# A change to a kernel

A Trainium2 kernel in Tile. Each change is traced through the code before it is run; then its result is given, and at the end why.

## The inputs

From the reference program:

~~~python
D_MODEL = 1024
BATCH = 1
SEQ = 2048
DEPTH = 1
D_MIX = D_MODEL
D_A = D_MIX // 2
D_B = D_MIX - D_A
CHUNK = 128
H_A = 4
HD_A = D_A // H_A
H_B = 4
HD_B = D_B // H_B
CONV_W = 31
D_FF = 4 * D_MODEL
IN_COLS = 2 * D_A + 2 * D_B
EPS = 1e-6
kernel_name = "hybrid_sgu_conformer_conv_block"
_drawn_inputs = setup_inputs
def setup_inputs(seed: int = 0) -> dict:
    key = jax.random.key(seed)
    ks = jax.random.split(key, 20)
    f32 = jnp.float32
    nrm = lambda k, shape, scale: jax.random.normal(k, shape, f32) * scale
    return {
        "x": jax.random.normal(ks[0], (BATCH, SEQ, D_MODEL), f32),
        "norm1_g": 1.0 + nrm(ks[1], (DEPTH, D_MODEL), 0.05),
        "w_in": nrm(ks[2], (DEPTH, D_MODEL, IN_COLS), D_MODEL ** -0.5),
        "sgu_ln_g": 1.0 + nrm(ks[3], (DEPTH, D_A), 0.05),
        "sgu_ln_b": nrm(ks[4], (DEPTH, D_A), 0.02),
        "sgu_w": nrm(ks[5], (DEPTH, H_A, CHUNK, CHUNK), CHUNK ** -0.5),
        "sgu_b": 1.0 + nrm(ks[6], (DEPTH, H_A, CHUNK), 0.1),
        "conv_w": nrm(ks[7], (DEPTH, CONV_W, D_B), CONV_W ** -0.5),
        "conv_b": nrm(ks[8], (DEPTH, D_B), 0.02),
        "conv_ln_g": 1.0 + nrm(ks[9], (DEPTH, D_B), 0.05),
        "conv_ln_b": nrm(ks[10], (DEPTH, D_B), 0.02),
        "w_out": nrm(ks[11], (DEPTH, D_MIX, D_MODEL), D_MIX ** -0.5),
        "norm2_g": 1.0 + nrm(ks[12], (DEPTH, D_MODEL), 0.05),
        "w_ff1": nrm(ks[13], (DEPTH, D_MODEL, D_FF), D_MODEL ** -0.5),
        "w_ff2": nrm(ks[14], (DEPTH, D_FF, D_MODEL), D_FF ** -0.5),
        "final_g": 1.0 + nrm(ks[15], (D_MODEL,), 0.05),
    }
def setup_inputs(seed=0):
    import zlib
    import numpy as np
    out = dict(_drawn_inputs(seed))
    spreads = {}
    factors = {'sgu_ln_g': 4.247,
     'sgu_ln_b': 24.792,
     'conv_b': 4.045,
     'conv_ln_b': 7.055,
     'conv_ln_g': 3.636,
     'sgu_b': 2.922}
    for name, (base, spread) in spreads.items():
        noise = np.random.default_rng([zlib.crc32(name.encode()), seed]).standard_normal(out[name].shape)
        drawn = base * np.exp(spread * noise) if base else spread * noise
        out[name] = __import__('jax').numpy.asarray(drawn.astype(out[name].dtype))
    for name, factor in factors.items():
        out[name] = (out[name] * factor).astype(out[name].dtype)
    return out
~~~

## The kernel

This version passes the check below.

~~~python
from contextlib import ExitStack
from itertools import chain
import concourse.bass as bass
import concourse.tile as tile
from concourse import mybir
from concourse.masks import make_identity
from concourse._compat import with_exitstack
F32 = mybir.dt.float32
F32R = mybir.dt.float32r
BF16 = mybir.dt.bfloat16
AF = mybir.ActivationFunctionType
ALU = mybir.AluOpType
P = 128
D = 1024
S = 2048
NB = 4
TB = 512
KD = D // P
NF = 32
TAPS = 31
HALO = TAPS - 1
EPS = 1e-6
V_G1, V_G2, V_LNG, V_LNB, V_CB, V_CG, V_CBE = 0, 8, 16, 20, 24, 28, 32
V_FG = 36
V_CW = 44
NV = V_CW + 4 * TAPS
SLOTS = 42
G_SLOTS = 7
T_SLOTS = 10
AHEAD = 3
LAG = 1.5
W2_PACE = (0.3, 0.2, 0.65, 0.5)
SLACK = 2.0
ORDER = (1, 5, 6, 2, 7, 3, 4)
ORDER2 = (1, 2, 5, 6, 7, 3, 4)
GPS_LEAD = [5.0]
class Clock:
    def __init__(self):
        self.time = 0.0
class Clocked:
    def __init__(self, engine, cost, clock=None):
        self.engine, self.cost, self.clock = engine, cost, clock or Clock()
    @property
    def time(self):
        return self.clock.time
    @time.setter
    def time(self, t):
        self.clock.time = t
    def __getattr__(self, name):
        op = getattr(self.engine, name)
        def call(out, *args, **kwargs):
            n = 1
            for d in out.shape[1:]:
                n *= d
            self.time += self.cost(n)
            return op(out, *args, **kwargs)
        return call
@with_exitstack
def hybrid_block_kernel(
    ctx: ExitStack,
    tc: tile.TileContext,
    x: bass.AP,
    xt: bass.AP,
    w_ct: bass.AP,
    w_v: bass.AP,
    w_o: bass.AP,
    w_1: bass.AP,
    w_2: bass.AP,
    sgu_wt: bass.AP,
    sgu_b: bass.AP,
    vecs: bass.AP,
    out: bass.AP,
):
    nc = tc.nc
    dve = Clocked(nc.vector, lambda n: 0.35 if n <= 128 else 0.17 + n / 960.0)
    dcv = Clocked(nc.vector, lambda n: 0.26 + n / 960.0, dve.clock)
    dsb = Clocked(nc.vector, lambda n: 0.22 + n / 512.0 if n <= 512 else n / 640.0, dve.clock)
    gps = Clocked(nc.gpsimd, lambda n: 0.35 + n / 488.0)
    pe = Clocked(nc.tensor, lambda n: 0.0135 + n / 2400.0)
    pe4 = Clocked(nc.tensor, lambda n: 0.0135 + n / 600.0, pe.clock)
    const = ctx.enter_context(tc.tile_pool(name="const", bufs=1))
    small = ctx.enter_context(tc.tile_pool(name="small", bufs=4))
    dram = ctx.enter_context(tc.tile_pool(name="dram", bufs=1, space=bass.MemoryType.DRAM))
    def pool(stack, name, bufs, psum=False):
        return stack.enter_context(tc.tile_pool(
            name=name, bufs=bufs, reuse_waits="tile",
            space=bass.MemoryType.PSUM if psum else bass.MemoryType.SB))
    slots = pool(ctx, "slots", SLOTS)
    gpool = pool(ctx, "gpool", G_SLOTS)
    t2 = pool(ctx, "t2", T_SLOTS)
    wsum = pool(ctx, "wsum", 6)
    banks = {}
    early = ctx.enter_context(ExitStack())
    banks["mm"] = pool(early, "ps_mm", 5, True)
    banks["cv"] = pool(early, "ps_cv", 1, True)
    banks["tp"] = pool(early, "ps_tp", 2, True)
    p_d = dram.tile([2, 4, P, 2, TB], F32, name="p_d")
    x1_d = dram.tile([NB, 4, P, 1024], F32, name="x1_d")
    f_d = [dram.tile([8, 4, P, 2, TB], F32, name=f"f_d{i}") for i in range(2)]
    w2_d = dram.tile([8, 7, 2, P, 2, 512], F32, name="w2_d")
    w1_d = dram.tile([2, 7, P, 2, 512], F32, name="w1_d")
    def slot(name, dtype=F32):
        return slots.tile([P, 1024], dtype, tag="s", name=name)
    def slot2(name):
        return slots.tile([P, 2, 512], F32R, tag="s", name=name)
    def tmp(name, dtype=F32):
        return t2.tile([P, 512], dtype, tag="tmp", name=name)
    def bank(kind, name):
        return banks[kind].tile([P, 512], F32, tag=kind, name=name)
    def mm_tile(name):
        return bank("mm", name)
    def tp_tile(name):
        return bank("tp", name)
    def tiny(name, n=4):
        return small.tile([P, n], F32, tag=f"{name}{n}", name=name)
    def act_pair(name):
        return slot(f"{name}_hi", F32R), slot(f"{name}_lo", F32R)
    def split(src, hi, lo):
        nc.scalar.copy(hi, src)
        rest(src, hi, lo)
    def rest(src, hi, lo):
        n = src.shape[1]
        for e in (gps, dsb):
            e.time = max(e.time, pe.time - 8.0)
        e = gps if gps.time < max(pe.time + GPS_LEAD[0], dsb.time - 2.0) else dsb
        e.tensor_tensor(lo, src, hi.bitcast(F32), op=ALU.subtract)
    def split2(src, name):
        o = slot2(name)
        split(src, o[:, 0, :], o[:, 1, :])
        return o
    def halves(pair):
        return [(pair[0][:, a * 512:a * 512 + 512], pair[1][:, a * 512:a * 512 + 512])
                for a in range(2)]
    def mm3(ps, lhs, rhs, start, stop):
        (lh, ll), (rh, rl) = lhs, rhs
        for n, (a, b) in enumerate(((lh, rh), (lh, rl), (ll, rh))):
            pe.matmul(ps, a, b, start=start and n == 0, stop=stop and n == 2,
                      skip_group_check=True)
    def blk(hl, k):
        sl = slice(k * P, k * P + P)
        return hl[0][:, sl], hl[1][:, sl]
    def col_ap(c):
        return w_ct[c].rearrange("p k c -> p (k c)")
    stage_weights = {
        "g": [col_ap(c) for j in range(4) for c in (12 + j, 8 + j)],
        "v": [w_v[kp].rearrange("p a c -> p (a c)") for kp in range(4)]
        + [col_ap(j) for j in range(4)],
        "o": [w_o[n, a] for n in range(4) for a in range(2)],
    }
    stream = [ap for stage in "vgvgvgovgooo" for ap in stage_weights[stage]]
    raws, loaded = [], []
    taken = [0]
    def load_w(n):
        while len(raws) < min(n, len(stream)):
            raw = slot("raw")
            nc.sync.dma_start(raw, stream[len(raws)])
            raws.append(raw)
    def prefetch(n):
        while len(loaded) < min(n, len(stream)):
            load_w(len(loaded) + 1)
            hi, lo = act_pair("w")
            split(raws[len(loaded)], hi, lo)
            loaded.append((hi, lo))
            load_w(len(loaded) + 1)
    def next_w(ahead=AHEAD):
        prefetch(taken[0] + 1 + ahead)
        taken[0] += 1
        return loaded[taken[0] - 1]
    vec = const.tile([P, NV], F32, name="vec")
    nc.sync.dma_start(vec, vecs)
    ident = const.tile([P, P], F32, name="ident")
    make_identity(nc, ident)
    ones = const.tile([P, P], F32, name="ones")
    nc.vector.memset(ones, 1.0)
    nhalf = const.tile([P, 1], F32, name="nhalf")
    nc.vector.memset(nhalf, -0.5)
    wt = const.tile([P, 4, P], F32, name="wt")
    cbias = const.tile([P, 4, P], F32, name="cbias")
    def v(off, j):
        return vec[:, off + j:off + j + 1]
    def rsqrt(dst, src, mul):
        n = dst.shape[1]
        ve = tiny("ve")
        dve.tensor_scalar(ve[:, :n], src, mul, EPS, op0=ALU.mult, op1=ALU.add)
        nc.gpsimd.tensor_tensor(dst, ve[:, :n], nhalf.to_broadcast([P, n]), op=ALU.pow)
    def centre(mv, rs):
        rsqrt(rs, mv[:, :, 1], 1.0)
        nb = tiny("nb")
        dve.scalar_tensor_tensor(nb, mv[:, :, 0], -1.0, rs, op0=ALU.mult, op1=ALU.mult)
        return nb
    waiting, chains, tails = [], [], []
    def conv_chain(j, g, dst):
        acc = bank("cv", "acc")
        c = None
        for k in range(TAPS):
            cw = V_CW + j * TAPS + k
            w = vec[:, cw:cw + 1]
            if k == 0:
                dcv.tensor_scalar(acc, g[:, 0:TB], w, v(V_CB, j), op0=ALU.mult, op1=ALU.add)
            else:
                if k == TAPS - 1:
                    c = tmp("c")
                dcv.scalar_tensor_tensor(
                    acc if c is None else c, g[:, k:k + TB], w, acc, op0=ALU.mult, op1=ALU.add)
            yield
        tails.append([dve.time + LAG, conv_tail(j, c, dst)])
    def conv_tail(j, c, dst):
        pt = tp_tile("ct")
        st = small.tile([P, 4, 6], F32, tag="st", name="st")
        mv = small.tile([P, 4, 2], F32, tag="mv", name="mv")
        rs = tiny("rs")
        for i in range(4):
            pe4.transpose(pt[:, i * P:(i + 1) * P], c[:, i * P:(i + 1) * P], ident)
        for i in range(4):
            dve.bn_stats(st[:, i, :], pt[:, i * P:(i + 1) * P])
        for i in range(4):
            dve.bn_aggr(mv[:, i, :], st[:, i, :])
        nb = centre(mv, rs)
        yield dve.time + 2 * LAG
        for i in range(4):
            nc.scalar.activation(
                c[:, i * P:(i + 1) * P], pt[:, i * P:(i + 1) * P], AF.Identity,
                scale=rs[:, i:i + 1], bias=nb[:, i:i + 1])
        yield dve.time + LAG
        pb = tp_tile("cb")
        for i in range(4):
            pe4.transpose(pb[:, i * P:(i + 1) * P], c[:, i * P:(i + 1) * P], ident)
        y = dst.place(4 + j, "y")
        nc.scalar.activation(y, pb, AF.Silu, scale=v(V_CG, j), bias=v(V_CBE, j))
        dst.done(4 + j)
        yield None
    def background():
        for t in list(tails):
            if pe.time >= t[0]:
                t[0] = next(t[1])
                if t[0] is None:
                    tails.remove(t)
        while dve.time < pe.time - SLACK:
            while len(chains) < 1 and waiting:
                chains.append(waiting.pop(0))
            if not chains:
                dve.time = max(dve.time, pe.time - SLACK)
                return
            ch = chains.pop(0)
            if next(ch, 0) != 0:
                chains.append(ch)
    class Parts:
        def __init__(self, b):
            self.b, self.at, self.pairs, self.ready = b, [None] * KD, [None] * 4, set()
        def claim(self, *pairs):
            for p in pairs:
                if self.pairs[p] is None:
                    self.pairs[p] = slot("part")
                    for a in range(2):
                        self.at[2 * p + a] = self.pairs[p][:, a * 512:a * 512 + 512]
        def place(self, k, name):
            if self.b < 2:
                self.claim(k // 2)
            else:
                self.at[k] = tmp(name)
            return self.at[k]
        def done(self, k):
            self.ready.add(k)
            if self.b >= 2:
                nc.sync.dma_start(p_d[self.b - 2, k // 2, :, k % 2, :], self.at[k])
        def reload(self):
            for p in range(4):
                while not {2 * p, 2 * p + 1} <= self.ready:
                    yield
                self.claim(p)
                nc.sync.dma_start(
                    self.pairs[p].rearrange("p (a t) -> p a t", a=2), p_d[self.b - 2, p])
                yield
    h = [[] for _ in range(NB)]
    parts = [Parts(b) for b in range(NB)]
    mix = [[] for _ in range(NB)]
    xr = [[] for _ in range(NB)]
    acc = [[] for _ in range(NB)]
    xt1 = [[] for _ in range(NB)]
    r2 = [const.tile([P, 4], F32, name=f"r2_{b}") for b in range(NB)]
    queue = []
    def tick(n=2):
        while n and queue:
            if next(queue[0], 0) == 0:
                queue.pop(0)
            else:
                n -= 1
        background()
    slow = []
    def stage_tick():
        put_off()
        if slow and next(slow[0], 0) == 0:
            slow.pop(0)
        tick()
    def drain(left=0):
        while len(queue) > left:
            if next(queue[0], 0) == 0:
                queue.pop(0)
            elif waiting or chains or tails:
                pe.time += 0.1
                background()
    def norm1(b, r):
        ss = tiny("ss")
        xin = []
        def load(i):
            xin.append(slot("xin"))
            nc.sync.dma_start(xin[i], x[(4 * b + i) * P:(4 * b + i + 1) * P, :])
        load(0)
        for i in range(4):
            if i < 3:
                load(i + 1)
            yield
            junk = t2.tile([P, 1024], BF16, tag="tmp", name="junk")
            nc.scalar.activation(junk, xin[i], AF.Square, accum_out=ss[:, i:i + 1])
        rsqrt(r, ss, 1.0 / D)
    def spread(r, ps):
        dg = tmp("dg")
        n = r.shape[1]
        dsb.tensor_tensor(
            dg.rearrange("p (n t) -> p n t", t=P)[:, :n, :],
            ident.unsqueeze(1).to_broadcast([P, n, P]),
            r.unsqueeze(2).to_broadcast([P, n, P]), op=ALU.mult)
        yield
        pe4.matmul(ps, ones, dg[:, :n * P], start=True, stop=True)
    def make_h(b, h):
        r = tiny("r1")
        yield from norm1(b, r)
        yield
        ps = tp_tile("rbc")
        yield from spread(r, ps)
        hf = []
        def load(k):
            hf.append(tmp("hf"))
            nc.sync.dma_start(hf[k], xt[b, k // 2, :, k % 2, :])
        load(0)
        for k in range(KD):
            if k < KD - 1:
                load(k + 1)
            yield
            if k % 2 == 0:
                pair = halves(act_pair("h"))
            dve.scalar_tensor_tensor(
                hf[k], hf[k], v(V_G1, k), ps, op0=ALU.mult, op1=ALU.mult)
            split(hf[k], *pair[k % 2])
            h.append(pair[k % 2])
    def split_mix(src, mix):
        pair = None
        for k in range(KD):
            if k % 2 == 0:
                pair = halves(act_pair("m"))
            while k not in src.ready:
                yield
            split(src.at[k], *pair[k % 2])
            mix.append(pair[k % 2])
            yield
    def load_resid(b, kp):
        t = slot("xr")
        nc.sync.dma_start(t, xt[b, kp].rearrange("p a t -> p (a t)"))
        xt1[b].append(t)
        xr[b] += [t[:, 0:512], t[:, 512:1024]]
    def load_resids(b):
        for kp in range(4):
            load_resid(b, kp)
            yield
    def square_add(acc, src, last=False):
        sq = tmp("sq")[:, :src.shape[1]]
        nc.scalar.activation(sq, src, AF.Square)
        if not acc or last:
            acc.append(sq)
        else:
            gps.tensor_tensor(acc[0], acc[0], sq, op=ALU.add)
    def feature_sums(acc, n):
        pc = tp_tile("ssum")
        for i in range(n):
            for k, sq in enumerate(acc):
                pe4.matmul(pc[:, i:i + 1], sq[:, i * P:(i + 1) * P], ones[:, 0:1],
                           start=k == 0, stop=k == len(acc) - 1)
        return pc[:, :n]
    def columns(h, name):
        w = next_w()
        ps = mm_tile(name)
        for k in range(KD):
            mm3(ps, blk(w, k), h[k], k == 0, k == KD - 1)
        return ps
    halo = [None] * 4
    def stage_g(b, h, dst, late, r_rows=None):
        if b < 2:
            dst.claim(2, 3)
        for j in range(4):
            pg = columns(h, "pg")
            sg = tmp("sg")
            if r_rows is None:
                nc.scalar.activation(sg, pg, AF.Sigmoid)
            else:
                dve.tensor_tensor(sg, pg, r_rows, op=ALU.mult)
                nc.scalar.activation(sg, sg, AF.Sigmoid)
                nc.gpsimd.tensor_tensor(sg, sg, r_rows, op=ALU.mult)
            if late:
                late.pop()()
            stage_tick()
            pv = columns(h, "pv")
            g = gpool.tile([P, HALO + TB], F32, tag="g", name="g")
            if b == 0:
                nc.gpsimd.memset(g[:, :HALO], 0.0)
            else:
                nc.gpsimd.tensor_copy(g[:, :HALO], halo[j])
            dve.tensor_tensor(g[:, HALO:], pv, sg, op=ALU.mult)
            if b < NB - 1:
                halo[j] = small.tile([P, HALO], F32, tag="halo", name="halo", bufs=5)
                nc.gpsimd.tensor_copy(halo[j], g[:, TB:])
            waiting.append(conv_chain(j, g, dst))
            stage_tick()
    def stage_v(b, h, dst, r=None):
        ps = [mm_tile("pvv") for _ in range(4)]
        for kp in range(4):
            w = halves(next_w())
            for i in range(4):
                for a in range(2):
                    k = 2 * kp + a
                    mm3(ps[i], blk(h[k], i), w[a], k == 0, k == KD - 1)
            stage_tick()
        mv = small.tile([P, 4, 2], F32, tag="mv", name="vmv")
        rs = tiny("rs")
        gv = []
        for i in range(4):
            gv.append(tmp("gv"))
            nc.scalar.activation(
                gv[i], ps[i], AF.Gelu, scale=1.0 if r is None else r[:, i:i + 1])
            st = small.tile([P, 6], F32, tag="vst", name="vst")
            dve.bn_stats(st, gv[i])
            dve.bn_aggr(mv[:, i, :], st)
        nb = centre(mv, rs)
        r_rows = None
        if r is not None:
            pr = tp_tile("rbc")
            for _ in spread(r, pr):
                pass
            r_rows = slot("r_rows")[:, :512]
            dve.tensor_copy(r_rows, pr)
        def gate(j, u):
            pm = tp_tile("sgu")
            for i in range(4):
                pe4.matmul(
                    pm[:, i * P:(i + 1) * P], gv[i][:, j * P:(j + 1) * P], wt[:, j, :],
                    start=True, stop=True)
            pm3 = pm.rearrange("p (c t) -> p c t", t=P)
            dve.scalar_tensor_tensor(
                pm3, pm3, v(V_LNG, j), cbias[:, j:j + 1, :].to_broadcast([P, 4, P]),
                op0=ALU.mult, op1=ALU.add)
            dve.tensor_tensor(u, pm, u, op=ALU.mult)
            dst.done(j)
        late = []
        for j in range(4):
            pu = columns(h, "pu")
            u = dst.place(j, "u")
            if r_rows is not None:
                dve.tensor_tensor(u, pu, r_rows, op=ALU.mult)
            nc.scalar.activation(u, pu if r_rows is None else u, AF.Gelu)
            if j == 0:
                for i in range(4):
                    nc.scalar.activation(
                        gv[i], gv[i], AF.Identity, scale=rs[:, i:i + 1], bias=nb[:, i:i + 1])
            else:
                gate(*late.pop())
            late.append((j, u))
            stage_tick()
        return [lambda: gate(*late.pop())], r_rows
    due = []
    def later(n, f):
        due.append([n, f])
    def beat():
        put_off()
        background()
    def put_off():
        now = []
        for d in due:
            d[0] -= 1
            if d[0] <= 0:
                now.append(d)
        for d in now:
            due.remove(d)
            d[1]()
    def w_hi():
        load_w(len(loaded) + 1)
        hi, lo = act_pair("w")
        nc.scalar.copy(hi, raws[len(loaded)])
        loaded.append((hi, lo))
    def w_lo(n):
        rest(raws[n], *loaded[n])
    def row_scale(b):
        r = r2[b]
        def spread_out():
            ps = tp_tile("rbc")
            g = spread(r, ps)
            next(g)
            def product():
                next(g, 0)
                later(1, lambda: nc.scalar.copy(r_rows[b // 2][:, b % 2, :], ps))
            later(1, product)
        def sums():
            ps = feature_sums(acc[b], 4)
            later(1, lambda: rsqrt(r, ps, 1.0 / D))
            later(3, spread_out)
        return sums
    r_rows = {}
    def stage_o(b, at):
        if b % 2 == 0:
            r_rows[b // 2] = slot("rr").rearrange("p (a t) -> p a t", a=2)
        def evict(d, ps):
            def square():
                square_add(acc[b], xr[b][d], d == KD - 1)
                if d == KD - 1:
                    later(2, row_scale(b))
            def go():
                dve.tensor_tensor(xr[b][d], ps, xr[b][d], op=ALU.add)
                later(1, square)
                if d % 2:
                    later(1, lambda: nc.sync.dma_start(x1_d[b, d // 2], xt1[b][d // 2]))
                at(d)
            return go
        first = taken[0]
        for d in range(KD):
            taken[0] += 1
            ps = mm_tile("po")
            for half in range(2):
                while len(loaded) <= first + d:
                    w_hi()
                    w_lo(len(loaded) - 1)
                w = loaded[first + d]
                for k in range(4 * half, 4 * half + 4):
                    mm3(ps, blk(w, (0, 4, 1, 5, 2, 6, 3, 7)[k]), mix[b][k], k == 0, k == KD - 1)
                n = first + d + 2
                if half == 0:
                    load_w(min(n + 2, first + KD))
                    while len(loaded) <= min(n, first + KD - 1):
                        later(2, lambda k=len(loaded): w_lo(k))
                        w_hi()
                beat()
                if half:
                    later(1, evict(d, ps))
                at((d, half))
    xk = []
    for kp in range(4):
        load_w(min(kp + 1, 2))
        xk.append(slot("xk"))
        nc.sync.dma_start(xk[kp], xt[0, kp].rearrange("p a t -> p (a t)"))
    r0 = tiny("r1")
    stats = norm1(0, r0)
    next(stats)
    nc.sync.dma_start(wt, sgu_wt.rearrange("h s t -> s h t"))
    nc.sync.dma_start(cbias, sgu_b.unsqueeze(0).to_broadcast([P, 4, P]))
    nc.gpsimd.affine_select(
        out=wt, in_=wt, pattern=[[0, 4], [1, P]], compare_op=ALU.is_ge, fill=0.0,
        base=0, channel_multiplier=-1)
    for kp in range(4):
        prefetch(kp + 1)
        for a, hl in enumerate(halves(act_pair("h"))):
            xa = xk[kp][:, a * 512:a * 512 + 512]
            g1 = v(V_G1, 2 * kp + a)
            nc.scalar.activation(hl[0], xa, AF.Copy, scale=g1)
            dve.scalar_tensor_tensor(
                hl[1], xa, g1, hl[0].bitcast(F32), op0=ALU.mult, op1=ALU.subtract)
            h[0].append(hl)
    queue.append(stats)
    def make_cbias():
        for j in range(4):
            ps = tp_tile("rowsum")
            pe4.matmul(ps[:, :P], ones, wt[:, j, :], start=True, stop=True)
            dve.scalar_tensor_tensor(
                cbias[:, j, :], ps[:, :P], v(V_LNB, j), cbias[:, j, :], op0=ALU.mult, op1=ALU.add)
            yield
    def first_units():
        for m in range(2):
            raw = [slot("wraw"), slot("wraw")]
            for a in range(2):
                nc.sync.dma_start(raw[a], w_1[m, a])
            (r11, r12), (r21, r22) = [(t[:, :512], t[:, 512:]) for t in raw]
            s1, s2 = [wsum.tile([P, 512], F32, tag="ws", name="ws") for _ in range(2)]
            for i in ORDER:
                yield
                out, x, y, op = {
                    5: (s1, r21, r22, ALU.add), 6: (s2, s1, r11, ALU.subtract),
                    7: (r21, r21, r11, ALU.subtract), 3: (s1, r12, s2, ALU.subtract),
                }.get(i, [{1: r11, 2: r12, 4: r22}.get(i), None, None, None])
                if op is not None:
                    gps.tensor_tensor(out, x, y, op=op)
                o = split2(out, "w1o")
                nc.sync.dma_start(w1_d[m, i - 1], o.bitcast(F32))
    queue.append(make_cbias())
    late, rows0 = stage_v(0, h[0], parts[0], r0)
    queue.append(make_h(1, h[1]))
    stage_g(0, h[0], parts[0], late, rows0)
    drain()
    late, _ = stage_v(1, h[1], parts[1])
    queue.append(make_h(2, h[2]))
    slow.append(first_units())
    stage_g(1, h[1], parts[1], late)
    drain()
    late, _ = stage_v(2, h[2], parts[2])
    queue.append(split_mix(parts[0], mix[0]))
    queue.append(load_resids(0))
    stage_g(2, h[2], parts[2], late)
    drain()
    queue.append(make_h(3, h[3]))
    with tc.manual_schedule():
        stage_o(0, lambda d: tick(1))
    drain()
    late, _ = stage_v(3, h[3], parts[3])
    queue.append(split_mix(parts[1], mix[1]))
    queue.append(load_resids(1))
    stage_g(3, h[3], parts[3], late)
    drain()
    BANK = {1: ("y", True), 2: ("x", True), 5: ("z", True), 6: ("y", False), 7: ("y", False),
            3: ("z", False), 4: ("y", False)}
    INTO = {1: (0, 0), 2: (0, 0), 5: (1, 1), 6: (0, 1), 7: (1, 1), 3: (0, 1), 4: (1, 0)}
    class Pipe:
        def __init__(self, items, name, post=None):
            self.items, self.name, self.post = list(items), name, post
            self.at, self.src, self.ops = [0] * 5, {}, {}
        def run(self, *upto):
            for s, n in zip(range(4, -1, -1), upto):
                while self.at[s] < min(n, len(self.items)):
                    self.one(s)
        def one(self, s):
            if s and self.at[s - 1] <= self.at[s]:
                self.one(s - 1)
            self.step(s, self.at[s])
            self.at[s] += 1
        def step(self, s, n):
            key, load, make = self.items[n]
            if s == 0:
                load()
            elif make is None:
                pass
            elif s == 1:
                self.src[key] = make()
            elif s == 2:
                self.ops[key] = slot2(self.name)
                nc.scalar.copy(self.ops[key][:, 0, :], self.src[key])
            elif s == 3:
                o = self.ops[key]
                rest(self.src.pop(key), o[:, 0, :], o[:, 1, :])
            elif self.post:
                self.post(key, self.ops.pop(key))
        def upto(self, n):
            for s in range(5):
                while self.at[s] < min(n, len(self.items)):
                    self.one(s)
        def get(self, key):
            n = next(n for n in range(len(self.items)) if self.items[n][0] == key)
            self.upto(n + 1)
            return self.ops.pop(key, None)
    def order_of(units):
        return ORDER if len(units) == 1 else ORDER2
    def left(src, units, tag):
        raw, sums = {}, {}
        def loader(m):
            def load():
                raw[m] = [slot("wraw"), slot("wraw")]
                for a in range(2):
                    nc.sync.dma_start(raw[m][a], src[m, a])
            return load
        def maker(m, i):
            def make():
                (r11, r12), (r21, r22) = [(t[:, :512], t[:, 512:]) for t in raw[m]]
                if i in (5, 6):
                    sums[m, i] = wsum.tile([P, 512], F32, tag="ws", name="ws")
                out, x, y, op = {
                    5: (sums.get((m, 5)), r21, r22, ALU.add),
                    6: (sums.get((m, 6)), sums.get((m, 5)), r11, ALU.subtract),
                    7: (r21, *((r11, r21) if tag == "w2" else (r21, r11)), ALU.subtract),
                    3: (sums.get((m, 5)), r12, sums.get((m, 6)), ALU.subtract)}.get(i, [None] * 4)
                if out is None:
                    return {1: r11, 2: r12, 4: r22}[i]
                dsb.tensor_tensor(out, x, y, op=op)
                return out
            return make
        for i in order_of(units):
            for m in units:
                yield (tag, m, i), loader(m) if i == 1 else lambda: None, maker(m, i)
    def stored(units, tag):
        for i in order_of(units):
            for m in units:
                yield (tag, m, i), lambda key=(tag, m, i): fetch(key), None
    def fetch(key):
        wst.ops[key] = slot2("w1o")
        nc.sync.dma_start(wst.ops[key].bitcast(F32), w1_d[key[1], key[2] - 1])
    def product(i, m, bks, w, rhs):
        kind, first = BANK[i]
        if first:
            bks[m, kind] = mm_tile("p" + kind)
        ps = bks[m, kind]
        for j in range(4):
            mm3(ps, [w[:, n, j * P:(j + 1) * P] for n in range(2)],
                [rhs[j][:, n, :] for n in range(2)], first and j == 0, j == 3)
        return ps
    def multiply(tag, groups, pair, out, at):
        bks, rhs, n = {}, hops[pair], 0
        for units in groups:
            for i in order_of(units):
                for m in units:
                    w = wst.get((tag, m, i))
                    out(m, i, product(i, m, bks, w, rhs[i]))
                    used[0] += 1
                    u = used[0]
                    lag = (3, 4, 5, 7) if n > 16 else (2, 3, 4, 6)
                    beat()
                    wst.run(u, *(min(u + k, 112 * (pair + 1)) for k in lag))
                    beside()
                    at(n)
                    n += 1
    UNITS = [[0, 1], *([m] for m in range(2, 14)), [14, 15]]
    used = [0]
    wst = Pipe(chain(*[(left(w_1, u, tag) if u[0] else stored(u, tag))
                     for tag in ("u0", "u1") for u in UNITS]), "w1o")
    def store_w2(key, o):
        nc.scalar.dma_start(w2_d[key[1] // 2, key[2] - 1, key[1] % 2], o.bitcast(F32))
    w2st = Pipe(chain(*[left(w_2, [m], "w2") for m in range(16)]), "w2p", store_w2)
    pace = {"w2": 0.0, "done": 0.0}
    def beside(n=1):
        if pace["w2"]:
            pace["done"] += pace["w2"]
            k = int(pace["done"])
            w2st.run(k - 1, k, k + 1, k + 1, k + 2)
        tick(n)
    hops = [{i: [None] * 4 for i in ORDER} for _ in range(2)]
    def hop(pair, i, j):
        b = 2 * pair
        x11, x12 = xr[b][2 * j], xr[b + 1][2 * j] if i > 2 else None
        x21, x22 = xr[b][2 * j + 1], xr[b + 1][2 * j + 1] if i > 2 else None
        g1, g2 = v(V_G2, 2 * j), v(V_G2, 2 * j + 1)
        src = {1: x11, 2: x21, 5: x11, 6: x11, 7: x12, 3: x22, 4: x11}[i]
        def scaled():
            x, g = {1: (x11, g1), 2: (x21, g2), 7: (x22, g2)}[i]
            nc.scalar.activation(x, x, AF.Copy, scale=g)
        def combine():
            if i == 4:
                dsb.tensor_tensor(x11, x21, x11, op=ALU.subtract)
            else:
                x, g, y = {5: (x12, g1, x11), 6: (x22, g2, x11), 7: (x12, g1, x22)}[i]
                dsb.scalar_tensor_tensor(src, x, g, y, op0=ALU.mult, op1=ALU.subtract)
        def high():
            hops[pair][i][j] = slot2("hop")
            nc.scalar.copy(hops[pair][i][j][:, 0, :], src)
        def low():
            o = hops[pair][i][j]
            rest(src, o[:, 0, :], o[:, 1, :])
        steps = {1: [scaled], 2: [scaled], 7: [scaled, combine], 3: []}.get(i, [combine])
        for n, f in enumerate([*steps, high, low]):
            later(n + 1, f)
    def first_at(pair):
        def at(d):
            if isinstance(d, tuple):
                n = 2 * d[0] + d[1]
                if n < 8:
                    hop(pair, 1 + n % 2, n // 2)
                if n > 8:
                    wst.run(*[used[0]] * 4, used[0] + (n - 7) * 5 // 8)
                beside()
            else:
                hop(pair, 6 if d % 2 else 5, d // 2)
        return at
    REST = [(i, j) for i in ORDER2[4:] for j in range(4)]
    def rest_at(pair, n):
        for q, (i, j) in enumerate(REST):
            if q * 3 // 4 == n:
                hop(pair, i, j)
    def up_out(pair):
        kept = {}
        def out(m, i, ps):
            blk_ = INTO[i]
            r = r_rows[pair][:, blk_[1], :]
            def copy():
                kept[m, blk_] = tmp("c")
                nc.scalar.copy(kept[m, blk_], ps)
            def finish():
                if i == 4:
                    src, c = ps, tmp("c")
                else:
                    c = kept.pop((m, blk_))
                    src = c if i == 7 else ps
                    dve.tensor_tensor(src, ps, c, op=ALU.add)
                (dsb if i == 7 else dve).scalar_tensor_tensor(
                    c, src, 0.0, r, op0=ALU.max, op1=ALU.mult)
                later(1, lambda: nc.scalar.activation(c, c, AF.Square))
                later(2, lambda: nc.scalar.dma_start(
                    f_d[pair][m // 2, 2 * blk_[0] + blk_[1], :, m % 2, :], c))
            later(1, copy if i in (1, 5, 6) else finish)
        return out
    def reopen_banks(phase, **count):
        early.close()
        st = ctx.enter_context(ExitStack())
        for kind, n in count.items():
            banks[kind] = pool(st, f"ps_{kind}_{phase}", n, True)
        return st
    def reload(b):
        p = parts[b]
        g = p.reload()
        def load(n):
            while p.pairs[n] is None:
                next(g)
                if p.pairs[n] is None:
                    yield
        yield from load(0)
        yield
        yield from load(1)
        yield
        for k in range(KD):
            if k % 2 == 0:
                pair = halves(act_pair("m"))
                yield from load(min(k // 2 + 2, 3))
            nc.scalar.copy(pair[k % 2][0], p.at[k])
            later(1, lambda k=k, hl=pair[k % 2]: rest(p.at[k], *hl))
            mix[b].append(pair[k % 2])
            yield
    def at_up0(n):
        rest_at(0, n)
        pace["w2"] = W2_PACE[0] if 14 <= n < 98 else 0.0
        n -= 98
        if n == 3:
            queue.append(reload(2))
        if n in (6, 8, 10):
            load_w(len(raws) + 1)
        if n in (9, 11):
            w_hi()
            later(1, lambda k=len(loaded) - 1: w_lo(k))
        if 9 <= n < 13:
            load_resid(2, n - 9)
    GPS_LEAD[0] = 1.5
    def at_o2(d):
        if d == (0, 0):
            queue.append(reload(3))
            pace["w2"] = W2_PACE[1]
        if isinstance(d, tuple):
            beside()
            n = 2 * d[0] + d[1]
            if 8 <= n < 12:
                load_resid(3, n - 8)
    with tc.manual_schedule():
        stage_o(1, first_at(0))
        multiply("u0", UNITS, 0, up_out(0), at_up0)
        stage_o(2, at_o2)
        pace["w2"] = 0.0
        w2st.run(*[w2st.at[2]] * 5)
        stage_o(3, first_at(1))
    dn = {"x": [[] for _ in range(NB)]}
    def load_x1(b, kp):
        x = slot("x1")
        nc.sync.dma_start(x, x1_d[b, kp])
        dn["x"][b] += [x[:, 0:512], x[:, 512:1024]]
    DOWN = (1, 5, 6, 3, 7, 2, 4)
    STEPS = ([(1, j) for j in range(4)] + [(5, j) for j in range(3)] + [(6, j) for j in range(4)]
             + [(3, j) for j in range(3)] + [(5, 3)] + [(7, j) for j in range(4)] + [(3, 3)]
             + [(2, j) for j in range(4)] + [(4, j) for j in range(4)])
    LAST = {(0, 0): 2, (1, 1): 7, (0, 1): 3, (1, 0): 4}
    def right(b, i, j):
        (b11, b12), (b21, b22) = b
        def sub(out, x, y):
            dsb.tensor_tensor(out, x, y, op=ALU.subtract)
        if i == 5:
            sub(b11, b12, b11)
        elif i == 6:
            sub(b11, b22, b11)
        elif i == 7:
            sub(b12, b22, b12)
        elif i == 4:
            sub(b11, b21, b11)
        return {1: b11, 2: b21, 5: b11, 6: b11, 7: b12, 3: b22, 4: b11}[i]
    def f_ops(pair, n, ops, w2):
        fr = {}
        for i in (0, 1, 3, 2):
            fr[i] = slot("fraw")
            nc.sync.dma_start(fr[i], f_d[pair][n, i].rearrange("p m t -> p (m t)"))
        b = [[fr[0], fr[1]], [fr[2], fr[3]]]
        for i in DOWN:
            w2[i] = []
            for m in range(2):
                if pair == 0:
                    w2st.get(("w2", 2 * n + m, i))
                w2[i].append(slot2("w2o"))
                nc.sync.dma_start(w2[i][m].bitcast(F32), w2_d[n, i - 1, m])
            ops[i] = act_pair("fo")
            split(right(b, i, 0), *ops[i])
            yield
    fops, w2s = [{} for _ in range(16)], [{} for _ in range(16)]
    gens = chain(*[f_ops(n // 8, n % 8, fops[n], w2s[n]) for n in range(16)])
    def finish(b, acc):
        for _ in range(4):
            yield
        r = tiny("r1")
        rsqrt(r, feature_sums(acc, 4), 1.0 / D)
        yield
        ps = tp_tile("rbc3")
        yield from spread(r, ps)
        x = dn["x"][b]
        for k in range(KD):
            yield
            dve.scalar_tensor_tensor(x[k], x[k], v(V_FG, k), ps, op0=ALU.mult, op1=ALU.mult)
            if k % 2:
                for a in range(2):
                    nc.sync.dma_start(out[b, k // 2, :, a, :], x[k - 1 + a])
    def down_chunk(pair, n, after):
        ops, w2 = fops[8 * pair + n], w2s[8 * pair + n]
        bks = {}
        accs = down_accs[pair]
        done = [0, 0]
        for i, j in STEPS:
            bank_, first = BANK[i]
            a, t = INTO[i]
            if first:
                bks[bank_, j] = mm_tile("py")
            ps = bks[bank_, j]
            for m in range(2):
                hl = [o[:, m * 512:m * 512 + 512] for o in ops[i]]
                mm3(ps, [w2[i][m][:, k, j * P:(j + 1) * P] for k in range(2)], hl,
                    first and m == 0, m == 1)
            x = dn["x"][2 * pair + t][2 * j + a]
            dve.tensor_tensor(x, ps, x, op=ALU.add)
            if n == 7 and LAST[a, t] == i:
                done[t] += 1
                square_add(accs[t], x, done[t] == 8)
                if done[t] == 8:
                    queue.append(finish(2 * pair + t, accs[t]))
            if j == 3:
                after(n, i)
                beside(2)
            elif j == 1:
                beside(0)
            else:
                tick(1)
    down_accs = [[[], []], [[], []]]
    def at_up1(n):
        rest_at(1, n)
        pace["w2"] = W2_PACE[2] if 14 <= n < 98 else 0.0
        n -= 98
        if n >= 2 and n % 2 == 0:
            for k in range(n - 2, n):
                if k < 8:
                    load_x1(k % 2, k // 2)
        if n >= 8 and n % 2 == 0:
            next(gens)
    with tc.manual_schedule():
        multiply("u1", UNITS, 1, up_out(1), at_up1)
        while due:
            beat()
    reopen_banks("d", mm=7, tp=1)
    pace["w2"] = W2_PACE[3]
    def after_down(pair):
        def after(n, i):
            next(gens, 0)
            if n == 7 and pair == 0:
                for k in range(8):
                    if k * 7 // 8 == DOWN.index(i):
                        load_x1(2 + k % 2, k // 2)
        return after
    for pair in range(2):
        for n in range(8):
            down_chunk(pair, n, after_down(pair))
    drain()
_INS = ["x", "xt", "w_ct", "w_v", "w_o", "w_1", "w_2", "sgu_wt", "sgu_b", "vecs"]
def kernel(x, norm1_g, w_in, sgu_ln_g, sgu_ln_b, sgu_w, sgu_b, conv_w, conv_b,
           conv_ln_g, conv_ln_b, w_out, norm2_g, w_ff1, w_ff2, final_g):
    import numpy as np
    import concourse.bacc as bacc
    from concourse.bass_utils import run_bass_kernel_spmd
    def c(a):
        return np.ascontiguousarray(a)
    xs = np.asarray(x)[0]
    wi, wo = np.asarray(w_in)[0], np.asarray(w_out)[0]
    w1, w2 = np.asarray(w_ff1)[0], np.asarray(w_ff2)[0]
    def cols(a):
        return np.asarray(a)[0].reshape(-1, P).T
    cw = np.asarray(conv_w)[0].reshape(TAPS, 4, P).transpose(2, 1, 0).reshape(P, 4 * TAPS)
    arrays = {
        "x": c(xs),
        "xt": c(xs.reshape(NB, TB, 4, 2, P).transpose(0, 2, 4, 3, 1)),
        "w_ct": c(wi.reshape(KD, P, 16, P).transpose(2, 1, 0, 3)),
        "w_v": c(wi[:, 512:1024].reshape(4, 2, P, 512).transpose(0, 2, 1, 3)),
        "w_o": c(wo.reshape(4, 2, P, 4, 2, P).transpose(3, 4, 2, 1, 0, 5).reshape(4, 2, P, 1024)),
        "w_1": c(w1.reshape(4, 2, P, 16, 2, P).transpose(3, 4, 2, 1, 0, 5).reshape(16, 2, P, 1024)),
        "w_2": c(w2.reshape(16, 2, P, 4, 2, P).transpose(0, 4, 2, 1, 3, 5).reshape(16, 2, P, 1024)),
        "sgu_wt": c(np.asarray(sgu_w)[0].transpose(0, 2, 1)),
        "sgu_b": c(np.asarray(sgu_b)[0]),
        "vecs": c(np.concatenate(
            [cols(a) for a in (norm1_g, norm2_g, sgu_ln_g, sgu_ln_b, conv_b, conv_ln_g, conv_ln_b)]
            + [np.asarray(final_g).reshape(-1, P).T, cw], axis=1)),
    }
    nc = bacc.Bacc("TRN2", target_bir_lowering=False, num_devices=1,
                   dynamic_dma_scratch_size=1024)
    args, ins = [], {}
    for name in _INS:
        a = arrays[name]
        ins[f"in_{name}"] = a
        args.append(nc.dram_tensor(f"in_{name}", a.shape, mybir.dt.from_np(a.dtype), kind="ExternalInput").ap())
    o = nc.dram_tensor("out_0", (NB, 4, P, 2, TB), F32, kind="ExternalOutput").ap()
    with tile.TileContext(nc, schedule_with_timeline_sim=True) as tc:
        hybrid_block_kernel(tc, *args, o)
    r = run_bass_kernel_spmd(nc, [ins], core_ids=[0])
    y = r.results[0]["out_0"].transpose(0, 4, 1, 3, 2)
    return c(y).reshape(1, S, D)
~~~

## The check

Each version is built for the chip and then run in the instruction-level simulator with its race detector on. The run must end, and the outputs must be finite and agree with the reference within bounds. A version can fail by a data race, a semaphore race, a deadlock, NaN or inf, wrong values, a read of memory that it has not written, or a refusal by the build. The simulator fills memory that was never written with NaN and refuses most reads of bytes that still belong to an earlier tile. Tile gives a tile its slot at its first write; tiles of one tag take their slots in the order in which the code first writes them, while other ready work may be reordered; a deadlock over slots is found when the kernel is built. The race detector takes semaphore waits and drains, with what follows from them, as order. Queue order serves between TensorE's matmuls and transposes, except in the row-tile case below; on another engine it does not order a compute instruction's write after an earlier compute instruction's read, whatever the distance. It also counts as data races, when nothing orders them, two engines on one PSUM bank and 32-partition quadrant, reads included; two matmuls from different row tiles of one tiling mode into one bank and quadrant; and two Pool instructions in which different Q7 cores both read or both write the same 16 partitions, the cores being counted from each operand's start partition. A wait on an engine's compute instruction covers its earlier compute instructions. Most reads of SBUF or PSUM bytes last written under another tensor's name are refused, padding included.

## Change 1, to the kernel above

~~~diff
--- before.py
+++ after.py
@@ -24,13 +24,16 @@
 V_FG = 36
 V_CW = 44
 NV = V_CW + 4 * TAPS
-SLOTS = 42
+SLOTS = 41
 G_SLOTS = 7
 T_SLOTS = 10
+W_SUMS = 6
 AHEAD = 3
-LAG = 1.5
+LAG = 3.0
+MM_BANKS = 4
 W2_PACE = (0.3, 0.2, 0.65, 0.5)
 SLACK = 2.0
+BEHIND = 12.0
 ORDER = (1, 5, 6, 2, 7, 3, 4)
 ORDER2 = (1, 2, 5, 6, 7, 3, 4)
 GPS_LEAD = [5.0]
@@ -73,9 +76,9 @@
 ):
     nc = tc.nc
     dve = Clocked(nc.vector, lambda n: 0.35 if n <= 128 else 0.17 + n / 960.0)
-    dcv = Clocked(nc.vector, lambda n: 0.26 + n / 960.0, dve.clock)
+    dcv = Clocked(nc.vector, lambda n: 0.15 + n / 960.0, dve.clock)
     dsb = Clocked(nc.vector, lambda n: 0.22 + n / 512.0 if n <= 512 else n / 640.0, dve.clock)
-    gps = Clocked(nc.gpsimd, lambda n: 0.35 + n / 488.0)
+    gps = Clocked(nc.gpsimd, lambda n: 0.35 + n / 488.0 if n > 8 else 1.1)
     pe = Clocked(nc.tensor, lambda n: 0.0135 + n / 2400.0)
     pe4 = Clocked(nc.tensor, lambda n: 0.0135 + n / 600.0, pe.clock)
     const = ctx.enter_context(tc.tile_pool(name="const", bufs=1))
@@ -88,12 +91,12 @@
     slots = pool(ctx, "slots", SLOTS)
     gpool = pool(ctx, "gpool", G_SLOTS)
     t2 = pool(ctx, "t2", T_SLOTS)
-    wsum = pool(ctx, "wsum", 6)
+    wsum = pool(ctx, "wsum", W_SUMS)
     banks = {}
     early = ctx.enter_context(ExitStack())
-    banks["mm"] = pool(early, "ps_mm", 5, True)
-    banks["cv"] = pool(early, "ps_cv", 1, True)
-    banks["tp"] = pool(early, "ps_tp", 2, True)
+    banks["mm"] = pool(early, "ps_mm", MM_BANKS, True)
+    banks["cv"] = pool(early, "ps_cv", 2, True)
+    banks["tp"] = pool(early, "ps_tp", 6 - MM_BANKS, True)
     p_d = dram.tile([2, 4, P, 2, TB], F32, name="p_d")
     x1_d = dram.tile([NB, 4, P, 1024], F32, name="x1_d")
     f_d = [dram.tile([8, 4, P, 2, TB], F32, name=f"f_d{i}") for i in range(2)]
@@ -182,7 +185,7 @@
         n = dst.shape[1]
         ve = tiny("ve")
         dve.tensor_scalar(ve[:, :n], src, mul, EPS, op0=ALU.mult, op1=ALU.add)
-        nc.gpsimd.tensor_tensor(dst, ve[:, :n], nhalf.to_broadcast([P, n]), op=ALU.pow)
+        gps.tensor_tensor(dst, ve[:, :n], nhalf.to_broadcast([P, n]), op=ALU.pow)
     def centre(mv, rs):
         rsqrt(rs, mv[:, :, 1], 1.0)
         nb = tiny("nb")
@@ -208,23 +211,30 @@
         pt = tp_tile("ct")
         st = small.tile([P, 4, 6], F32, tag="st", name="st")
         mv = small.tile([P, 4, 2], F32, tag="mv", name="mv")
-        rs = tiny("rs")
+        rs, ve = tiny("rs"), tiny("ve")
         for i in range(4):
             pe4.transpose(pt[:, i * P:(i + 1) * P], c[:, i * P:(i + 1) * P], ident)
+        yield pe.time + 1.0
         for i in range(4):
             dve.bn_stats(st[:, i, :], pt[:, i * P:(i + 1) * P])
         for i in range(4):
             dve.bn_aggr(mv[:, i, :], st[:, i, :])
-        nb = centre(mv, rs)
-        yield dve.time + 2 * LAG
+        dve.tensor_scalar(ve, mv[:, :, 1], 1.0, EPS, op0=ALU.mult, op1=ALU.add)
+        yield dve.time + LAG
+        gps.tensor_tensor(rs, ve, nhalf.to_broadcast([P, 4]), op=ALU.pow)
+        yield pe.time + 1.0
+        nb = tiny("nb")
+        dve.scalar_tensor_tensor(nb, mv[:, :, 0], -1.0, rs, op0=ALU.mult, op1=ALU.mult)
+        yield dve.time + LAG
         for i in range(4):
             nc.scalar.activation(
                 c[:, i * P:(i + 1) * P], pt[:, i * P:(i + 1) * P], AF.Identity,
                 scale=rs[:, i:i + 1], bias=nb[:, i:i + 1])
-        yield dve.time + LAG
+        yield pe.time + LAG
         pb = tp_tile("cb")
         for i in range(4):
             pe4.transpose(pb[:, i * P:(i + 1) * P], c[:, i * P:(i + 1) * P], ident)
+        yield pe.time + 1.0
         y = dst.place(4 + j, "y")
         nc.scalar.activation(y, pb, AF.Silu, scale=v(V_CG, j), bias=v(V_CBE, j))
         dst.done(4 + j)
@@ -236,7 +246,7 @@
                 if t[0] is None:
                     tails.remove(t)
         while dve.time < pe.time - SLACK:
-            while len(chains) < 1 and waiting:
+            while len(chains) < 2 and waiting:
                 chains.append(waiting.pop(0))
             if not chains:
                 dve.time = max(dve.time, pe.time - SLACK)
@@ -466,8 +476,8 @@
             stage_tick()
         return [lambda: gate(*late.pop())], r_rows
     due = []
-    def later(n, f):
-        due.append([n, f])
+    def later(n, f, first=False):
+        due.append([n, f, first])
     def beat():
         put_off()
         background()
@@ -477,7 +487,7 @@
             d[0] -= 1
             if d[0] <= 0:
                 now.append(d)
-        for d in now:
+        for d in sorted(now, key=lambda d: not d[2]):
             due.remove(d)
             d[1]()
     def w_hi():
@@ -495,20 +505,18 @@
             next(g)
             def product():
                 next(g, 0)
-                later(1, lambda: nc.scalar.copy(r_rows[b // 2][:, b % 2, :], ps))
+                later(1, lambda: nc.scalar.copy(r_rows[:, b % 2, :], ps))
             later(1, product)
         def sums():
             ps = feature_sums(acc[b], 4)
             later(1, lambda: rsqrt(r, ps, 1.0 / D))
-            later(3, spread_out)
+            later(2, spread_out)
         return sums
-    r_rows = {}
+    r_rows = const.tile([P, 2, TB], F32, name="r_rows")
     def stage_o(b, at):
-        if b % 2 == 0:
-            r_rows[b // 2] = slot("rr").rearrange("p (a t) -> p a t", a=2)
         def evict(d, ps):
             def square():
-                square_add(acc[b], xr[b][d], d == KD - 1)
+                square_add(acc[b], xr[b][d])
                 if d == KD - 1:
                     later(2, row_scale(b))
             def go():
@@ -533,7 +541,7 @@
                 if half == 0:
                     load_w(min(n + 2, first + KD))
                     while len(loaded) <= min(n, first + KD - 1):
-                        later(2, lambda k=len(loaded): w_lo(k))
+                        later(1, lambda k=len(loaded): w_lo(k))
                         w_hi()
                 beat()
                 if half:
@@ -602,6 +610,7 @@
     stage_g(2, h[2], parts[2], late)
     drain()
     queue.append(make_h(3, h[3]))
+    dve.time += BEHIND
     with tc.manual_schedule():
         stage_o(0, lambda d: tick(1))
     drain()
@@ -769,7 +778,6 @@
         kept = {}
         def out(m, i, ps):
             blk_ = INTO[i]
-            r = r_rows[pair][:, blk_[1], :]
             def copy():
                 kept[m, blk_] = tmp("c")
                 nc.scalar.copy(kept[m, blk_], ps)
@@ -781,11 +789,11 @@
                     src = c if i == 7 else ps
                     dve.tensor_tensor(src, ps, c, op=ALU.add)
                 (dsb if i == 7 else dve).scalar_tensor_tensor(
-                    c, src, 0.0, r, op0=ALU.max, op1=ALU.mult)
+                    c, src, 0.0, r_rows[:, blk_[1], :], op0=ALU.max, op1=ALU.mult)
                 later(1, lambda: nc.scalar.activation(c, c, AF.Square))
                 later(2, lambda: nc.scalar.dma_start(
                     f_d[pair][m // 2, 2 * blk_[0] + blk_[1], :, m % 2, :], c))
-            later(1, copy if i in (1, 5, 6) else finish)
+            later(1, copy if i in (1, 5, 6) else finish, True)
         return out
     def reopen_banks(phase, **count):
         early.close()
@@ -836,12 +844,15 @@
             n = 2 * d[0] + d[1]
             if 8 <= n < 12:
                 load_resid(3, n - 8)
+    dve.time += BEHIND
     with tc.manual_schedule():
         stage_o(1, first_at(0))
         multiply("u0", UNITS, 0, up_out(0), at_up0)
         stage_o(2, at_o2)
         pace["w2"] = 0.0
-        w2st.run(*[w2st.at[2]] * 5)
+        k = w2st.at[2]
+        w2st.run(k - 1, *[k] * 4)
+        later(3, lambda: w2st.run(*[k] * 5))
         stage_o(3, first_at(1))
     dn = {"x": [[] for _ in range(NB)]}
     def load_x1(b, kp):
~~~

### Trace

1. The hunks in order.
 - Constants: `SLOTS` 42→41, `W_SUMS` 6 (same value), `LAG` 1.5→3, `MM_BANKS` 4, `BEHIND` 12.
 - Clocks: `dcv` and `gps` costs only.
 - PSUM pools: mm 5→4, cv 1→2, tp 2 (6−4).
 - `rsqrt`: the pow goes through `gps`.
 - `conv_tail`: `centre` is unrolled with more yields; tags `rs4`, `ve4`, `nb4`.
 - `background`: two chains live.
 - `later`/`put_off`: a `first` flag with a sorted run.
 - `row_scale`: `spread_out` after 2, not 3. `r_rows` becomes one const tile [P,2,512].
 - `square_add`: no separate last term. `w_lo` after 1 beat.
 - `dve.time += BEHIND` twice. `up_out`: reads `r_rows` directly and is queued first.
 - `w2st`: the last store is put off three beats.

2. Space. PSUM is 4+2+2 = 8 banks, each tile [P,512] F32 = 2 KiB, one bank, which is all eight. The later `mm=7, tp=1` is unchanged. In SBUF, `slots` loses 4096 B per partition and `r_rows` adds 2·512·4 = 4096 B, so the net is zero. The new tail tiles reuse tags `rs4`, `ve4` and `nb4`, which add none.

3. Do four mm banks suffice in `multiply`, under `manual_schedule`? Group [0,1] with `ORDER2`:
 - n=0,1 opens y0,y1; n=2 opens x0, and `out` registers `finish` with delay 1, which the `beat()` right after runs. So x0's read by `scalar_tensor_tensor` is written before n=4.
 - n=3 opens x1 (live y0,y1,x1, four at most); n=4 opens z0 in x0's slot; n=5 opens z1 after x1's finish. Live: y0,y1,z0,z1 = 4.
 - 6 and 7 accumulate into y, 3 ends z, 4 ends y. A single unit uses three banks.
 - At n=0 the last `po` is still held until the first beat; y0 makes two.
 Four banks suffice in written order.

4. `stage_v(3)` after `stage_o(0)`: `later(1, evict(d, ps))` for d=7 follows the last `beat()`, and `drain()` calls `tick`, which has no `put_off`. So po7 is still unread when `ps = [mm_tile("pvv") ...]` takes four tiles whose kp=0 matmuls precede the first `stage_tick()`. Does the fourth tile wait for a release written later? Yes: five banks held it before, four do not. This part is outside `manual_schedule`. The evict `tensor_tensor(xr[b][d], ps, xr[b][d])` needs only po7 and `xr`, neither dependent on the fourth `pvv`; as ready work it may go ahead. The order of first writes within tag mm is kept, so no cycle forms. It costs time only.

5. cv: each chain holds one `acc` until its 31st step; `len(chains) < 2` caps it at two, matching two banks. Both chains write on VectorE to different banks, in tiles tracked by Tile.

6. tp, two banks: can two tails plus another user need a third in written order? A tail holds `pt` from its transposes to the `Identity` activation, and takes `pb` only after that.
 - Outside manual sections: activation inputs (`rs`, `nb`) come from VectorE and Pool and need no tp tile, so they can go ahead of a waiting tp write.
 - `stage_o(0)`, manual: `make_h(3)` holds `rbc` from the 7th tick to the 15th. With 3 ticks per d (5.44 µs of PE time) that is roughly 13.6 to 30 µs. `BEHIND` = 12 stops the chains for about 12 µs. Two chains half out of phase then take about 20 µs of VectorE time before the next one ends, near 32 µs. An older tail holds one `pt`, which with `rbc` makes two.
 - But the phase is set by modelled clocks. A chain nearly done at the start would open a `pt` about 14 µs in, beside `rbc`, perhaps with an older `pt` delayed by `yield dve.time + LAG`. That would be three, and in a fixed order could be a deadlock. The printed lines do not give exact phases by hand; this stays open.

7. `stage_o(1)` and u0: chains of b=3 end about 21 µs apart, the last pair about 11. `pt` is held for four background steps of 2.72 µs, about 11 µs. `ssum` is held for one beat, as is `rbc`. Two at a time is usual; a third is possible but needs a coincidence.

8. `r_rows`, b=1: is it written before its first read? Beats in u0: evict 1, square 2, sums 4, rsqrt 5, spread 6, product 7, copy 8. The first read of index 1 is i=7 at n=8, in beat 9. The earlier finishes (i=2) read index 0, written after `stage_o(0)` during the `stage_tick` calls. With the old 3 the copy would land in beat 9, behind a `first` finish; 2 prevents that. Pair 1: b=2 writes index 0 after every u0 finish (each runs in its own beat), and u1 meets the same timing for b=3. Tile orders the ScalarE write after the VectorE reads. Closed.

9. `first` sorting moves only `copy`/`finish`, which touch `ps`, `kept`, `c` and `r_rows`. The stable sort keeps the rest in place, so `square` still precedes the hop steps on `xr`. `kept` entries are made by copies in earlier beats (i=1 n=0 before i=2 n=2).

10. `square_add` without `last`: `acc` holds one tile, summing all eight squares; `feature_sums` loops over one entry with start and stop both true. Same sum.

11. `w_lo` with delay 1: the lambda binds `k=len(loaded)` before `w_hi` appends that index; the beat following runs it. The weight is consumed two d later. Written before read.

12. `w2st.run(k - 1, *[k] * 4)`: stage 4 reaches k−1, stages 3 to 0 reach k. The later call finishes stage 4 in the third beat of `stage_o(3)`. The lambda closes over the kernel's `k`; no other statement at that scope assigns it, since the other uses are inside nested functions or comprehensions. `pace["w2"]` is 0 meanwhile. Closed.

13. `conv_tail` operands: `ve` [P,4] from `mv[:, :, 1]`, pow on Pool from SBUF only (Pool has no PSUM access by the Trainium skill's PSUM page), `nb` on VectorE after `rs`. All are written before being read. `small` has four buffers for each of these tags; two tails plus `stage_v` need three of `mv`, `rs` and `nb`.

14. Slots at 41: the removed `rr` offsets the cut from `stage_o(0)`'s end on. Before that, `stage_o(0)` counts mix 8, xr 4, h3 8, parts[1] 4, weights 6, raws 2, xin 2 = 34. `stage_g(2)`: h2 8, parts 8, mix 8, xr 4, weights about 9, first units about 3 = 40. Both are within 41.

15. `tmp`, ten slots, u0 near beat 8: two i=5 copies, two i=6 copies, up to two being stored, `dg`, two `c`, perhaps `y`: about ten. It is tight, but `acc` now holds one tile fewer.

16. Weighing: values, operands, space and `r_rows` order close. The open item is a third tp tile in a manual section (step 6), possible rather than certain; `BEHIND` and the staggered chains keep it away. The riskiest new access is the single `r_rows`, closed by `later(2, spread_out)`. Forecast: it passes, with a slot deadlock the main alternative.

Verdict before the run: it passes the check (chance of passing: 69 in 100).

### Result

The version passed the check. It also gave the right result on a Trainium2 chip.

## Why change 1 passed

A near version read memory that it had not written, or went out of bounds:

~~~text
RuntimeError: Attempt to read data for sbuf tensor r_rows_107 (id: 16) accessed memory that's uninitialized
~~~

From that version to this one:

~~~diff
--- before.py
+++ after.py
@@ -511,5 +511,5 @@
             ps = feature_sums(acc[b], 4)
             later(1, lambda: rsqrt(r, ps, 1.0 / D))
-            later(3, spread_out)
+            later(2, spread_out)
         return sums
     r_rows = const.tile([P, 2, TB], F32, name="r_rows")
~~~

The weakest point is the first read of `r_rows[:, 1, :]` in the first pair. Tile orders accesses by the order in which the code writes them, so the copy must be issued before the read.

After the last beat of `stage_o(1)`, beat 1 of `multiply` runs `evict`. Beat 2 runs `square`, beat 4 `sums`, and beat 5 `rsqrt`. With `later(2, spread_out)`, the spread is in beat 6, the matmul in beat 7 and `nc.scalar.copy(r_rows[:, b % 2, :], ps)` in beat 8. Under `ORDER2` with two units, i=7 is first met at n=8, so its `finish` reads index 1 in beat 9.

The near version's `later(3, spread_out)` moves the copy to beat 9. There `sorted(now, key=lambda d: not d[2])` puts `finish` first, so it reads bytes that nothing has written. The message names `r_rows_107` as uninitialized, and this hunk is the only difference.

The earlier kernel also had 3. Its `for d in now` ran the copy first in beat 9, because it was queued during beat 8, before n=8 queued its `finish`.

In the second pair an early read would meet the first pair's scales (not run). The deciding rule comes from the code, and the message confirms it.

The trace in hindsight. Step 8 decided it: its beats recount to copy 8 and read 9, and it foresaw the fault that `later(3, spread_out)` makes.

Step 4 says "`drain()` calls `tick`"; it calls `next(queue[0], 0)` and `background()`. Neither reaches `put_off`, so its point stands.

Step 11 says "The weight is consumed two d later". In `stage_o(3)`, at d=0, the loop loads `first+1` as well, which is consumed one d later; the next `beat()` still runs `w_lo` first.

The pass settles the open tp doubt of step 6 and the tight counts of steps 14 and 15 for this build. Steps 6, 7, 14 and 15 rested on estimated phases or counts.

Step 14 says that the removed `rr` "offsets the cut from `stage_o(0)`'s end on", which is too wide. The old `rr` was held only from its first write to the last `finish` of its pair, so in `stage_o(2)` and in the down phase nothing makes up for the lost slot. Its "first units about 3" in `stage_g(2)` is an overcount in written order: `first_units` ends at the 15th of the 16 `stage_tick` calls of `stage_g(1)` and `stage_v(2)`.

To carry over. When deferred callbacks gain a priority flag and a shared buffer's writer is itself deferred, count the beat of the last writer against that of the first prioritized reader; a tie now puts the reader first.
